# Joined down-projection of the last FFN: the paired matmuls regrouped into a high pass and a low pass, with a separate wait for each weight part

A Trainium2 kernel in raw Bass, reviewed for correctness before it was run.

## The reference

~~~python
import math
import jax, jax.numpy as jnp
from jax import lax
import numpy as np
D_MODEL = 1024
BATCH = 1
SEQ = 256
DEPTH = 2
N_MIXERS = 2
N_META = 16
D_FF = 2816
CONV_WIDTH = 3
HEAD_DIM = 64
V_DIM = 2 * HEAD_DIM
N_HEADS = D_MODEL // (2 * HEAD_DIM)
ROT_DIM = HEAD_DIM // 4
ROPE_THETA = 500000.0
Q_BLOCK = 128
FRONT_PAD = Q_BLOCK - N_META
N_CONV_LAYERS = (DEPTH + N_MIXERS - 1) // N_MIXERS
N_ATTN_LAYERS = DEPTH // N_MIXERS
NORM_EPS = 1e-6
SUBLN_EPS = 1e-5
NEG_INF = -1e30
def rms_norm(t, g, eps=NORM_EPS):
    t32 = t.astype(jnp.float32)
    t32 = t32 * lax.rsqrt(jnp.mean(t32 * t32, axis=-1, keepdims=True) + eps)
    return t32.astype(t.dtype) * g.astype(t.dtype)
def swiglu(h, w_gu, w_down):
    g, u = jnp.split(h @ w_gu, 2, axis=-1)
    return (jax.nn.silu(g) * u) @ w_down
def short_conv_mixer(h, w_in, conv_w, w_out):
    b, c, xt = jnp.split(h @ w_in, 3, axis=-1)
    u = c * xt
    u = lax.conv_general_dilated(
        u, conv_w[:, None, :].astype(u.dtype),
        window_strides=(1,), padding=((CONV_WIDTH - 1, 0),),
        dimension_numbers=('NWC', 'WIO', 'NWC'),
        feature_group_count=u.shape[-1])
    return (b * u) @ w_out
def partial_rope(t, cos, sin):
    half = ROT_DIM // 2
    t1 = t[..., :half]
    t2 = t[..., half:ROT_DIM]
    c = cos[None, :, None, None, :]
    s = sin[None, :, None, None, :]
    return jnp.concatenate([t1 * c - t2 * s, t1 * s + t2 * c, t[..., ROT_DIM:]], axis=-1)
def diff_attention_mixer(h, w_qkv, lam_p, subln_g, w_o, lambda_init):
    bsz, seq_len, d = h.shape
    dt = h.dtype
    q, k, v = jnp.split(h @ w_qkv, 3, axis=-1)
    q = q.reshape(bsz, seq_len, N_HEADS, 2, HEAD_DIM)
    k = k.reshape(bsz, seq_len, N_HEADS, 2, HEAD_DIM)
    v = v.reshape(bsz, seq_len, N_HEADS, V_DIM)
    pos = jnp.arange(seq_len, dtype=jnp.float32)
    inv_freq = ROPE_THETA ** (-jnp.arange(0, ROT_DIM, 2, dtype=jnp.float32) / ROT_DIM)
    ang = pos[:, None] * inv_freq[None, :]
    cos = jnp.cos(ang).astype(dt)
    sin = jnp.sin(ang).astype(dt)
    q = partial_rope(q, cos, sin)
    k = partial_rope(k, cos, sin)
    q = jnp.pad(q, ((0, 0), (FRONT_PAD, 0), (0, 0), (0, 0), (0, 0))).transpose(0, 2, 3, 1, 4)
    k = jnp.pad(k, ((0, 0), (FRONT_PAD, 0), (0, 0), (0, 0), (0, 0))).transpose(0, 2, 3, 1, 4)
    v = jnp.pad(v, ((0, 0), (FRONT_PAD, 0), (0, 0), (0, 0))).transpose(0, 2, 1, 3)
    lp = seq_len + FRONT_PAD
    lam32 = lam_p.astype(jnp.float32)
    lam = (jnp.exp(jnp.sum(lam32[0] * lam32[1])) - jnp.exp(jnp.sum(lam32[2] * lam32[3]))
           + lambda_init)
    scale = HEAD_DIM ** -0.5
    outs = []
    for j in range(lp // Q_BLOCK):
        q0, q1 = j * Q_BLOCK, (j + 1) * Q_BLOCK
        qb = q[:, :, :, q0:q1]
        kb = k[:, :, :, :q1]
        vb = v[:, :, :q1]
        s = jnp.einsum('bhcqd,bhckd->bhcqk', qb, kb).astype(jnp.float32) * scale
        qi = jnp.arange(q0, q1)[:, None]
        ki = jnp.arange(q1)[None, :]
        mask = (ki <= qi) & (ki >= FRONT_PAD)
        p = jax.nn.softmax(jnp.where(mask, s, NEG_INF), axis=-1)
        a = p[:, :, 0] - lam * p[:, :, 1]
        outs.append(jnp.einsum('bhqk,bhkv->bhqv', a.astype(dt), vb))
    o = jnp.concatenate(outs, axis=2)[:, :, FRONT_PAD:]
    o = rms_norm(o, subln_g, SUBLN_EPS) * (1.0 - lambda_init)
    o = o.transpose(0, 2, 1, 3).reshape(bsz, seq_len, d)
    return o @ w_o
def first_inputs(seed: int = 0) -> dict:
    key = jax.random.key(seed)
    ks = jax.random.split(key, 20)
    def nrm(k, shape, scale):
        return jax.random.normal(k, shape, jnp.float32) * scale
    def gains(k, shape):
        return 1.0 + nrm(k, shape, 0.02)
    D = D_MODEL
    return {
        'x': nrm(ks[0], (BATCH, SEQ, D), 1.0),
        'meta_tokens': nrm(ks[1], (N_META, D), 1.0),
        'ln_ffn1': gains(ks[2], (DEPTH, 2, D)),
        'ffn1_w_gu': nrm(ks[3], (DEPTH, D, 2 * D_FF), D ** -0.5),
        'ffn1_w_down': nrm(ks[4], (DEPTH, D_FF, D), D_FF ** -0.5),
        'ln_mix': gains(ks[5], (DEPTH, 2, D)),
        'conv_w_in': nrm(ks[6], (N_CONV_LAYERS, D, 3 * D), D ** -0.5),
        'conv_w': nrm(ks[7], (N_CONV_LAYERS, CONV_WIDTH, D), CONV_WIDTH ** -0.5),
        'conv_w_out': nrm(ks[8], (N_CONV_LAYERS, D, D), D ** -0.5),
        'attn_w_qkv': nrm(ks[9], (N_ATTN_LAYERS, D, 3 * D), D ** -0.5),
        'attn_lambda': nrm(ks[10], (N_ATTN_LAYERS, 4, HEAD_DIM), 0.1),
        'attn_subln_g': gains(ks[11], (N_ATTN_LAYERS, V_DIM)),
        'attn_w_o': nrm(ks[12], (N_ATTN_LAYERS, D, D), D ** -0.5),
        'ln_ffn2': gains(ks[13], (DEPTH, 2, D)),
        'ffn2_w_gu': nrm(ks[14], (DEPTH, D, 2 * D_FF), D ** -0.5),
        'ffn2_w_down': nrm(ks[15], (DEPTH, D_FF, D), D_FF ** -0.5),
    }
def first_block(x, meta_tokens, ln_ffn1, ffn1_w_gu, ffn1_w_down, ln_mix,
              conv_w_in, conv_w, conv_w_out, attn_w_qkv, attn_lambda,
              attn_subln_g, attn_w_o, ln_ffn2, ffn2_w_gu, ffn2_w_down):
    bsz = x.shape[0]
    meta = jnp.broadcast_to(meta_tokens.astype(x.dtype)[None], (bsz, N_META, x.shape[-1]))
    h = jnp.concatenate([meta, x], axis=1)
    for i in range(DEPTH):
        f = swiglu(rms_norm(h, ln_ffn1[i, 0]), ffn1_w_gu[i], ffn1_w_down[i])
        h = h + 0.5 * rms_norm(f, ln_ffn1[i, 1])
        hn = rms_norm(h, ln_mix[i, 0])
        j = i // N_MIXERS
        if i % N_MIXERS == 0:
            m = short_conv_mixer(hn, conv_w_in[j], conv_w[j], conv_w_out[j])
        else:
            lambda_init = 0.8 - 0.6 * math.exp(-0.3 * i)
            m = diff_attention_mixer(hn, attn_w_qkv[j], attn_lambda[j],
                                     attn_subln_g[j], attn_w_o[j], lambda_init)
        h = h + rms_norm(m, ln_mix[i, 1])
        f = swiglu(rms_norm(h, ln_ffn2[i, 0]), ffn2_w_gu[i], ffn2_w_down[i])
        h = h + 0.5 * rms_norm(f, ln_ffn2[i, 1])
    return h[:, N_META:]
DEPTH_2 = 1
D_MIX = D_MODEL
GLA_WIDTH = D_MIX // 2
GLA_HEADS = 4
GLA_DK = GLA_WIDTH // 2 // GLA_HEADS
GLA_DV = GLA_WIDTH // GLA_HEADS
GLA_RANK = 16
GLA_TAU = 16.0
GLA_CHUNK = 64
DSA_WIDTH = D_MIX - GLA_WIDTH
DSA_HEADS = 8
DSA_DH = DSA_WIDTH // DSA_HEADS
DSA_PATTERN = ((128, 1), (512, 4), (2048, 16))
DSA_BLOCK = 128
REL_BUCKETS = 32
REL_MAX_DIST = 2048
D_FF_2 = 4 * D_MODEL
EPS = 1e-6
NEG = -1e30
IN_SPLITS = (
    GLA_HEADS * GLA_DK,
    GLA_HEADS * GLA_DK,
    GLA_WIDTH,
    GLA_WIDTH,
    GLA_RANK,
    DSA_WIDTH,
    DSA_WIDTH,
    DSA_WIDTH,
)
D_IN = sum(IN_SPLITS)
def rmsnorm(x, g):
    xf = x.astype(jnp.float32)
    y = xf * lax.rsqrt(jnp.mean(xf * xf, axis=-1, keepdims=True) + EPS)
    return (y * g.astype(jnp.float32)).astype(x.dtype)
def t5_bucket(dist):
    max_exact = REL_BUCKETS // 2
    n = np.maximum(dist, 0)
    large = max_exact + (np.log(np.maximum(n, 1) / max_exact)
                         / math.log(REL_MAX_DIST / max_exact)
                         * (REL_BUCKETS - max_exact)).astype(np.int32)
    large = np.minimum(large, REL_BUCKETS - 1)
    return np.where(n < max_exact, n, large).astype(np.int32)
def gla_mixer(q, k, v, glog):
    B, S, H, dk = q.shape
    dv = v.shape[-1]
    C = GLA_CHUNK
    n = S // C
    f32 = jnp.float32
    q = (q.astype(f32) * dk ** -0.5).reshape(B, n, C, H, dk)
    k = k.astype(f32).reshape(B, n, C, H, dk)
    v = v.astype(f32).reshape(B, n, C, H, dv)
    b = jnp.cumsum(glog.astype(f32).reshape(B, n, C, H, dk), axis=2)
    b_last = b[:, :, -1]
    q_dec = q * jnp.exp(b)
    k_inv = k * jnp.exp(-b)
    k_end = k * jnp.exp(b_last[:, :, None] - b)
    causal = jnp.tril(jnp.ones((C, C), dtype=bool))
    att = jnp.einsum('bnihk,bnjhk->bnhij', q_dec, k_inv)
    att = jnp.where(causal, att, 0.0)
    o_intra = jnp.einsum('bnhij,bnjhv->bnihv', att, v)
    inc = jnp.einsum('bnjhk,bnjhv->bnhkv', k_end, v)
    def step(state, inp):
        decay, upd = inp
        return decay[..., None] * state + upd, state
    _, s_prev = lax.scan(step, jnp.zeros((B, H, dk, dv), f32),
                         (jnp.exp(b_last).swapaxes(0, 1), inc.swapaxes(0, 1)))
    s_prev = s_prev.swapaxes(0, 1)
    o_inter = jnp.einsum('bnihk,bnhkv->bnihv', q_dec, s_prev)
    return (o_intra + o_inter).reshape(B, S, H, dv)
def dilated_branch(q, k, v, rel_bias, window, dilation):
    B, S, H, Dh = q.shape
    L = DSA_BLOCK
    span = window // dilation
    unit = dilation * L
    Sp = -(-S // unit) * unit
    n = Sp // dilation
    nb = n // L
    f32 = jnp.float32
    def to_sub(t):
        t = jnp.pad(t, ((0, 0), (0, Sp - S), (0, 0), (0, 0)))
        return t.reshape(B, n, dilation, H, Dh).transpose(0, 2, 3, 1, 4)
    def band(t):
        tb = jnp.pad(t, ((0, 0), (0, 0), (0, 0), (L, 0), (0, 0))).reshape(B, dilation, H, nb + 1, L, Dh)
        return jnp.concatenate([tb[:, :, :, :-1], tb[:, :, :, 1:]], axis=4)
    qb = to_sub(q).reshape(B, dilation, H, nb, L, Dh)
    kb = band(to_sub(k))
    vb = band(to_sub(v))
    steps = L + np.arange(L)[:, None] - np.arange(2 * L)[None, :]
    in_band = (steps >= 0) & (steps <= span)
    key_idx = np.arange(nb)[:, None, None] * L + np.arange(2 * L)[None, None, :] - L
    mask = jnp.asarray(in_band[None] & (key_idx >= 0))
    bias = jnp.transpose(rel_bias[t5_bucket(steps * dilation)], (2, 0, 1)).astype(f32)
    s = jnp.einsum('bdhcqe,bdhcke->bdhcqk', qb, kb).astype(f32) + bias[:, None]
    s = jnp.where(mask, s, NEG)
    m = jnp.max(s, axis=-1, keepdims=True)
    p = jnp.exp(s - m)
    den = jnp.sum(p, axis=-1, keepdims=True)
    o = jnp.einsum('bdhcqk,bdhcke->bdhcqe', p, vb.astype(f32)) / den
    lse = (m + jnp.log(den))[..., 0]
    o = o.reshape(B, dilation, H, n, Dh).transpose(0, 3, 1, 2, 4).reshape(B, Sp, H, Dh)[:, :S]
    lse = lse.reshape(B, dilation, H, n).transpose(0, 3, 1, 2).reshape(B, Sp, H)[:, :S]
    return o, lse
def dilated_mixer(q, k, v, rel_bias):
    q = q * DSA_DH ** -0.5
    outs, lses = [], []
    for window, dilation in DSA_PATTERN:
        o, lse = dilated_branch(q, k, v, rel_bias, window, dilation)
        outs.append(o)
        lses.append(lse)
    w = jax.nn.softmax(jnp.stack(lses, axis=0), axis=0)
    return jnp.sum(w[..., None] * jnp.stack(outs, axis=0), axis=0)
def second_inputs(seed: int = 0) -> dict:
    key = jax.random.key(seed)
    ks = jax.random.split(key, 16)
    f32 = jnp.float32
    nrm = lambda k, shape, scale: jax.random.normal(k, shape, f32) * scale
    return {
        "x": jax.random.normal(ks[0], (BATCH, SEQ, D_MODEL), f32),
        "attn_norm_g": 1.0 + nrm(ks[1], (DEPTH_2, D_MODEL), 0.02),
        "w_in": nrm(ks[2], (DEPTH_2, D_MODEL, D_IN), D_MODEL ** -0.5),
        "gla_gate_w2": nrm(ks[3], (DEPTH_2, GLA_RANK, GLA_HEADS * GLA_DK), GLA_RANK ** -0.5),
        "gla_gate_b": nrm(ks[4], (DEPTH_2, GLA_HEADS * GLA_DK), 0.1),
        "gla_norm_g": 1.0 + nrm(ks[5], (DEPTH_2, GLA_WIDTH), 0.02),
        "rel_bias": nrm(ks[6], (REL_BUCKETS, DSA_HEADS), 0.1),
        "w_out": nrm(ks[7], (DEPTH_2, D_MIX, D_MODEL), D_MIX ** -0.5),
        "mlp_norm_g": 1.0 + nrm(ks[8], (DEPTH_2, D_MODEL), 0.02),
        "w_ff1": nrm(ks[9], (DEPTH_2, D_MODEL, D_FF_2), D_MODEL ** -0.5),
        "w_ff2": nrm(ks[10], (DEPTH_2, D_FF_2, D_MODEL), D_FF_2 ** -0.5),
        "final_norm_g": 1.0 + nrm(ks[11], (D_MODEL,), 0.02),
    }
def second_block(x, attn_norm_g, w_in, gla_gate_w2, gla_gate_b, gla_norm_g, rel_bias,
              w_out, mlp_norm_g, w_ff1, w_ff2, final_norm_g):
    B, S, _ = x.shape
    split_at = [int(i) for i in np.cumsum(IN_SPLITS)[:-1]]
    h = x
    for l in range(DEPTH_2):
        nx = rmsnorm(h, attn_norm_g[l])
        proj = jnp.einsum('bsd,dp->bsp', nx, w_in[l])
        gq, gk, gv, gr, glow, dq, dk_, dv_ = jnp.split(proj, split_at, axis=-1)
        gate_pre = (jnp.einsum('bsr,rk->bsk', glow, gla_gate_w2[l]) + gla_gate_b[l]).astype(jnp.float32)
        glog = jax.nn.log_sigmoid(gate_pre) / GLA_TAU
        o_a = gla_mixer(gq.reshape(B, S, GLA_HEADS, GLA_DK),
                        gk.reshape(B, S, GLA_HEADS, GLA_DK),
                        gv.reshape(B, S, GLA_HEADS, GLA_DV),
                        glog.reshape(B, S, GLA_HEADS, GLA_DK))
        o_a = o_a * lax.rsqrt(jnp.mean(o_a * o_a, axis=-1, keepdims=True) + EPS)
        o_a = o_a * gla_norm_g[l].astype(jnp.float32).reshape(GLA_HEADS, GLA_DV)
        o_a = o_a.reshape(B, S, GLA_WIDTH) * jax.nn.silu(gr.astype(jnp.float32))
        o_b = dilated_mixer(dq.reshape(B, S, DSA_HEADS, DSA_DH),
                            dk_.reshape(B, S, DSA_HEADS, DSA_DH),
                            dv_.reshape(B, S, DSA_HEADS, DSA_DH),
                            rel_bias).reshape(B, S, DSA_WIDTH)
        mixed = jnp.concatenate([o_a, o_b], axis=-1).astype(h.dtype)
        h = h + jnp.einsum('bsm,md->bsd', mixed, w_out[l])
        nm = rmsnorm(h, mlp_norm_g[l])
        a = jnp.square(jax.nn.relu(jnp.einsum('bsd,df->bsf', nm, w_ff1[l])))
        h = h + jnp.einsum('bsf,fd->bsd', a, w_ff2[l])
    return rmsnorm(h, final_norm_g)
def setup_inputs(seed=0):
    out = dict(first_inputs(seed))
    for name, value in second_inputs(seed + 1).items():
        if name != "x":
            out[name + "_2"] = value
    return out
def reference(
    x, meta_tokens, ln_ffn1, ffn1_w_gu, ffn1_w_down, ln_mix, conv_w_in, conv_w, conv_w_out,
    attn_w_qkv, attn_lambda, attn_subln_g, attn_w_o, ln_ffn2, ffn2_w_gu, ffn2_w_down,
    attn_norm_g_2, w_in_2, gla_gate_w2_2, gla_gate_b_2, gla_norm_g_2, rel_bias_2, w_out_2,
    mlp_norm_g_2, w_ff1_2, w_ff2_2, final_norm_g_2,
):
    x = first_block(
        x, meta_tokens, ln_ffn1, ffn1_w_gu, ffn1_w_down, ln_mix, conv_w_in, conv_w, conv_w_out,
        attn_w_qkv, attn_lambda, attn_subln_g, attn_w_o, ln_ffn2, ffn2_w_gu, ffn2_w_down,
    )
    return second_block(
        x, attn_norm_g_2, w_in_2, gla_gate_w2_2, gla_gate_b_2, gla_norm_g_2, rel_bias_2,
        w_out_2, mlp_norm_g_2, w_ff1_2, w_ff2_2, final_norm_g_2,
    )
_drawn_inputs = setup_inputs
def setup_inputs(seed=0):
    import zlib
    import numpy as np
    out = dict(_drawn_inputs(seed))
    spreads = {}
    factors = {'attn_subln_g': 4.401,
     'ln_ffn2': 2.945,
     'attn_norm_g_2': 5.919,
     'gla_gate_b_2': 5.355,
     'gla_norm_g_2': 21.641,
     'rel_bias_2': 64.294,
     'mlp_norm_g_2': 14.701,
     'final_norm_g_2': 2.677}
    for name, (base, spread) in spreads.items():
        noise = np.random.default_rng([zlib.crc32(name.encode()), seed]).standard_normal(out[name].shape)
        drawn = base * np.exp(spread * noise) if base else spread * noise
        out[name] = __import__('jax').numpy.asarray(drawn.astype(out[name].dtype))
    for name, factor in factors.items():
        out[name] = (out[name] * factor).astype(out[name].dtype)
    return out
~~~

## The kernel before

This version passed the check below.

Parts that the change does not touch are left out, as marked.

~~~python
import math
from contextlib import ExitStack
import numpy as np
import concourse.bass as bass
from concourse import mybir
F32 = mybir.dt.float32
F32R = mybir.dt.float32r
BF16 = mybir.dt.bfloat16
ALU = mybir.AluOpType
ACT = mybir.ActivationFunctionType
AX = mybir.AxisListType
P = 128
D = 1024
KD = D // P
META = 16
SEQ = 256
T = META + SEQ
D_FF = 2816
KF = D_FF // P
D_FF2 = 4096
KF2 = D_FF2 // P
HEADS = 8
QT = SEQ // P
LAMBDA_INIT = 0.8 - 0.6 * math.exp(-0.3 * 1)
NORM_EPS, SUBLN_EPS = 1e-6, 1e-5
NEG = -1e30
ROT_HALF = 8
GLA_HEADS, GLA_CHUNK, GLA_TAU = 4, 64, 16.0
LN_EXP_SET = "natural_log_exp_and_others"
GU_T, DN_T, TRI_T, PROJ_T, FF_T = 2 * KD, KF, 3 * KD, 2 * KD, 2 * KD
RAW, SPLIT = 4, 2
PIECES = ((0, 1), (1, 2), (2, 4), (4, 6), (6, 8))
GROUPS = 4
GROUP = P // GROUPS
SLOT = TRI_T * P
GU_N, DN_N, TRI_N, PROJ_N, FF1_N, FF2_N = KF, KD, KD, KD // 2, KF2 // 2, 2 * KD
STREAM = [
# ... lines 38 to 46 left out
FIRST = {}
WIDTH = []
# ... lines 49 to 51 left out
BLOCKS = len(WIDTH)
COL = {}
# ... lines 54 to 60 left out
PARAMS = _at
OUT_TILES = ([(k, m) for k in range(KD - 1) for m in range(6)] + [(k, 6) for k in range(4)]
             + [(KD - 1, m) for m in range(6)] + [(k, 6) for k in range(4, KD)] + [(k, 7) for k in range(KD)])
SWAP = [*range(ROT_HALF, 2 * ROT_HALF), *range(ROT_HALF), *range(2 * ROT_HALF, 32)]
# ... lines 65 to 95 left out
def two_blocks(nc, w, params_h, squares, rope_mask, onehot, weight, w_glow, gate_w, rel_bias, out):
    with ExitStack() as ctx:
        def sb(name, shape, dt=F32, at=ctx):
            return at.enter_context(nc.sbuf_tensor(name, shape, dt))
        def sem(name):
            return ctx.enter_context(nc.semaphore(name))
# ... lines 102 to 204 left out
        GQ, GK, GV, GR = 0, 2, 4, 8
        DQ, DK, DV = 12, 13, 14
        g_ke = proj[:, GV:GV + 4, :].rearrange("p (t c) s -> p t c s", t=2)
        g_att = proj[:, GQ:GQ + 4, :].rearrange("p a s -> p (a s)").rearrange("p (n i) -> p n i", n=8)
        by_dist_dram = nc.dram_tensor("by_dist_dram", [HEADS, 512], F32, kind="Internal").ap()
        ps = ctx.enter_context(nc.psum_tensor("ps", [P, 8, 512], F32))
        SUM = 6
# ... lines 212 to 266 left out
        GU_CREDIT, F_CREDIT, CV_CREDIT = 4, 4, 2
        SUB = [("ffn", "ffn1_pre0", "ffn1_post0", 0), ("conv", "mix_pre0", "mix_post0", None),
               ("ffn", "ffn2_pre0", "ffn2_post0", 1), ("ffn", "ffn1_pre1", "ffn1_post1", 2),
               ("attn", "mix_pre1", "mix_post1", None), ("ffn", "ffn2_pre1", "ffn2_post1", 3)]
        ENTER = ["gu0", "conv_in", "gu1", "gu2", "qkv", "gu3", "mix_in", "ff1"]
        STATE_BANK = (6, 7, 5)
        APART = (0, 1, 2, 3, 5)
        TO_GU = (1, 2)
        AHEAD = 4
        IN_THIRDS = (1, 4, 6)
        FIRST_SQUARES = 4
        SCORE_BANK, TURN_BANK, D_OUT_BANK = 2, 4, 5
        MIX_BANK = (0, 1, 6, 7)
        O_BANK, MEAN_BANK, SPREAD_BANK = 6, 5, 4
        VALUE_BANK = {1: 3}
        OUT_PIECES = ((0, 2), (2, 4), (4, 6), (6, 7), (7, 8))
# ... lines 283 to 285 left out
        def w_piece(q):
            a, b = PIECES[q]
            slot = a // (KD // 2)
            return slot, slice((a - slot * KD // 2) * 4 * P, (b - slot * KD // 2) * 4 * P)
        def piece(tiles, q):
            slot, cols = w_piece(q)
            return tiles[slot][:, cols]
# ... lines 293 to 308 left out
        def loop(eng, count, body, first=0, peel=0):
# ... lines 310 to 316 left out
            for i in range(first + rounds * 4, count):
                body(i, i % 4)
        def scores_at(t, c=None):
            keys = META + P * (t + 1)
            at = 0 if t == 1 else T
# ... lines 322 to 341 left out
        def _(sp):
            for name, count, tiles in STREAM:
                n0 = FIRST[name]
                def load(i, j):
                    slot = (n0 + j) % RAW
                    if not (isinstance(i, int) and n0 + i < RAW):
                        sp.wait_ge(lo_ready, i + (n0 - RAW + 1))
                    src = w[name][i, :, :] if isinstance(i, int) else w[name][bass.ds(i, 1), :, :].rearrange("a p c -> (a p) c")
                    sp.dma_start(w_raw[slot][:, 0:tiles * P], src).then_inc(landed[slot], 16)
                if n0 == 0:
                    for q in range(len(PIECES)):
                        slot, cols = w_piece(q)
                        sp.dma_start(w_raw[slot][:, cols], w[name][slot, :, cols]).then_inc(piece_landed[q], 16)
                        if q > 0:
                            sp.dma_start(*h_piece(q)).then_inc(h_landed[q], 16)
# ... lines 357 to 402 left out
        def _(act):
            def split_hi(n, j, width):
                act.wait_ge(landed[j], (n // 4 + 1) * 16 if isinstance(n, int) else n * 4 + (16 - 4 * j))
                if not (isinstance(n, int) and n < SPLIT):
                    act.wait_ge(block_used, n - (SPLIT - 1))
                act.activation(w_hi[j % SPLIT][:, 0:width], w_raw[j][:, 0:width], ACT.Copy).then_inc(hi_ready, 1)
            def first_hi(q):
                act.wait_ge(piece_landed[q], 16)
                act.activation(piece(w_hi, q), piece(w_raw, q), ACT.Copy).then_inc(piece_sem(piece_hi, hi_ready, q)[0], 1)
            def next_hi(name, count, i, j):
                n0 = FIRST[name]
# ... lines 414 to 426 left out
            def last_third_hi(q):
                n = FIRST[ENTER[q]] + 1
                act.activation(w_hi[n % SPLIT][:, 2 * KD * P:3 * KD * P], w_raw[n % 4][:, 2 * KD * P:3 * KD * P], ACT.Copy)\
                   .then_inc(hi_ready, 1)
            def root(s, c0, bank, summed, count):
                act.wait_ge(summed, count)
# ... lines 433 to 448 left out
            def third_hi(name):
# ... lines 450 to 453 left out
                act.activation(w_hi[n % SPLIT][:, KD * P:2 * KD * P], w_raw[n % 4][:, KD * P:2 * KD * P], ACT.Copy)\
                   .then_inc(hi_ready, 1)
            def pre_parts(q, c0, gain):
                for n, k in enumerate(order(q)):
# ... lines 458 to 504 left out
            def hidden(name, f, c0):
                n0, width = FIRST[name], T - c0
                def silu(i, j):
                    act.wait_ge(gu_scaled, i * 2 + (2 * KF * f + 1 + GU_CREDIT))
                    act.activation(gate[j % 2][:, 0:width], gate[j % 2][:, 0:width], ACT.Silu).then_inc(act_ready, 1)
                def hidden_hi(i, j):
                    act.wait_ge(hid_ready, i + (KF * f + 1))
                    act.activation(hid_hi[:, bass.ds(i * T + c0, width)], up[j % 2][:, 0:width], ACT.Copy)\
                       .then_inc(hid_hi_ready, 1)
# ... lines 514 to 547 left out
            def convolution():
                n0 = FIRST["conv_in"]
                def out_hi_half(s):
# ... lines 551 to 555 left out
                    act.activation(w_hi[n % SPLIT][:, cols], w_raw[n % 4][:, cols], ACT.Copy)\
                       .then_inc(hi_ready if s else left_hi_ready, 1)
                def step(i, j, last=False):
                    if last:
# ... lines 560 to 661 left out
            def gu_hi_half(s):
                n = FIRST["gu3"]
                cols = slice(s * KD * P, (s + 1) * KD * P)
                if s == 0:
                    act.wait_ge(landed[n % 4], (n // 4 + 1) * 16)
                    act.wait_ge(block_used, n - (SPLIT - 1))
                act.activation(w_hi[n % SPLIT][:, cols], w_raw[n % 4][:, cols], ACT.Copy).then_inc(hi_ready if s else left_gu_hi, 1)
            def out_squares(u, gain):
                n0 = FIRST["attn_out"]
# ... lines 671 to 697 left out
            def mixers():
# ... lines 699 to 756 left out
                def mix_hi_half(s):
# ... lines 758 to 762 left out
                    act.activation(w_hi[n % SPLIT][:, cols], w_raw[n % 4][:, cols], ACT.Copy)\
                       .then_inc(hi_ready if s else left_mix_hi, 1)
                exponentials(0)
                next_hi("mix_in", TRI_N, 6, 2)
# ... lines 767 to 792 left out
            def wide_hidden():
                def step(i, j):
                    if not isinstance(i, int) or i > 1:
                        next_hi("ff1", FF1_N, i, j)
                    act.wait_ge(hid_ready, i + (4 * KF + 1))
                    act.activation(hid_hi[:, bass.ds(i * 2 * SEQ, 2 * SEQ)], hid[j % 2][:, :], ACT.Copy)\
                       .then_inc(hid_hi_ready, 1)
# ... lines 800 to 873 left out
        def _(dve):
            def split_lo(n, j, width):
                dve.wait_ge(hi_ready, n + 1)
                dve.tensor_tensor(w_lo[j % SPLIT][:, 0:width], w_raw[j][:, 0:width],
                                  w_hi[j % SPLIT][:, 0:width].bitcast(F32), ALU.subtract).then_inc(lo_ready, 1)
            def next_lo(name, count, i, j):
                n0 = FIRST[name]
# ... lines 881 to 885 left out
            def first_lo(q):
                dve.wait_ge(*piece_sem(piece_hi, hi_ready, q))
                dve.tensor_tensor(piece(w_lo, q), piece(w_raw, q), piece(w_hi, q).bitcast(F32),
                                  ALU.subtract).then_inc(piece_sem(piece_lo, lo_ready, q)[0], 1)
            def root(s, c0, bank):
                dve.wait_ge(r0_ready, s + 1)
# ... lines 892 to 932 left out
            def copy_groups(q, c0):
                dve.wait_ge(h_sq_grouped, q + 1)
                dve.tensor_scalar(h_sum[:, c0:T], ps[:, SUM + 1, c0:T], 1.0 / GROUP, None, ALU.mult).then_inc(h_sq_copied, 1)
            def third_lo(f, name, part):
                n = FIRST[name] + 2
                cols = slice(part * KD * P, (part + 1) * KD * P)
                dve.wait_ge(hi_ready if part else gate_hi_ready, n + 1 if part else f + 1)
                dve.tensor_tensor(w_lo[n % SPLIT][:, cols], w_raw[n % 4][:, cols], w_hi[n % SPLIT][:, cols].bitcast(F32),
                                  ALU.subtract).then_inc(lo_ready if part else gate_lo_ready, 1)
            def qkv_lo(i, a, b):
                n = FIRST["qkv"] + i
                cols = slice(a * KD * P, b * KD * P)
                dve.wait_ge(hi_ready, n + 1)
                mm = dve.tensor_tensor(w_lo[n % SPLIT][:, cols], w_raw[n % 4][:, cols], w_hi[n % SPLIT][:, cols].bitcast(F32),
                                       ALU.subtract)
                if b != 2:
                    mm.then_inc(lo_ready if b == 3 else left_lo_ready, 1)
            def lows_apart(u, c0, gain):
                for n in range(4):
# ... lines 952 to 972 left out
            def half_lo(name, i, part):
                n = FIRST[name] + i
                cols = slice(part * KD * P, (part + 1) * KD * P)
                dve.wait_ge(hi_ready, n + 1)
                dve.tensor_tensor(w_lo[n % SPLIT][:, cols], w_raw[n % 4][:, cols], w_hi[n % SPLIT][:, cols].bitcast(F32),
                                  ALU.subtract).then_inc(lo_ready if part else left_second if i == 1 else left_fourth, 1)
            def third_third(name, a, b):
                n = FIRST[name] + 2
                cols = slice(a * KD * P, b * KD * P)
                dve.wait_ge(hi_ready, n + 1)
                dve.tensor_tensor(w_lo[n % SPLIT][:, cols], w_raw[n % 4][:, cols], w_hi[n % SPLIT][:, cols].bitcast(F32),
                                  ALU.subtract).then_inc(lo_ready if b == 3 else left_third, 1)
            def third_of_second(part):
                n = FIRST["qkv"] + 1
                cols = slice(part * KD * P, (part + 1) * KD * P)
                dve.wait_ge(hi_ready if part == 2 else two_thirds, n + 1 if part == 2 else IN_THIRDS.index(4) + 1)
                dve.tensor_tensor(w_lo[n % SPLIT][:, cols], w_raw[n % 4][:, cols], w_hi[n % SPLIT][:, cols].bitcast(F32),
                                  ALU.subtract).then_inc(lo_ready if part == 2 else second_thirds, 1)
            def pre_root(q, s, c0, f, name):
                if q == 0:
# ... lines 993 to 1039 left out
            def hidden(name, f, c0):
                width = T - c0
                def take(i, j):
                    dve.wait_ge(block_used, 2 if isinstance(i, int) and i == 0 and f == 0 else i + (FIRST[name] + 1))
                    if not isinstance(i, int) or i >= 2:
                        dve.wait_ge(hid_lo_ready, i + (KF * f - 1))
                    bank = AHEAD if isinstance(i, int) and i == 0 else 2 * (j % 2)
                    dve.tensor_tensor(gate[j % 2][:, 0:width], rstd[:, c0:T], ps[:, bank, c0:T], ALU.mult)\
# ... lines 1048 to 1050 left out
                def times_gate(i, j):
                    t = up[j % 2][:, 0:width]
                    dve.wait_ge(act_ready, i + (KF * f + 1))
                    dve.wait_ge(gu_scaled, i * 2 + (2 * KF * f + 2 + GU_CREDIT))
                    dve.tensor_tensor(t, t, gate[j % 2][:, 0:width], ALU.mult).then_inc(hid_ready, 1)
                def hidden_lo(i, j):
                    at = i * T + c0
                    dve.wait_ge(hid_hi_ready, i + (KF * f + 1))
                    dve.tensor_tensor(hid_lo[:, bass.ds(at, width)], up[j % 2][:, 0:width],
                                      hid_hi[:, bass.ds(at, width)].bitcast(F32), ALU.subtract).then_inc(hid_lo_ready, 1)
# ... lines 1061 to 1099 left out
            def out_joined(name, u, next_gain):
# ... lines 1101 to 1103 left out
                for i in range(DN_N - 1):
# ... lines 1105 to 1107 left out
                    dve.wait_ge(f_copied, i + 1)
                    dve.tensor_tensor(both, other, both, ALU.add).then_inc(f_joined, 1)
                    next_lo(name, DN_N, i, i)
                    add_square(u, i, i % 2, META)
                    if i == 1:
                        lows_apart(u, META, next_gain)
            def convolution():
# ... lines 1115 to 1117 left out
                def out_lo_half(s):
                    n = FIRST["conv_out"] + 1
                    cols = slice(s * KD * P, (s + 1) * KD * P)
                    dve.wait_ge(hi_ready if s else left_hi_ready, n + 1 if s else 1)
                    mm = dve.tensor_tensor(w_lo[n % SPLIT][:, cols], w_raw[n % 4][:, cols], w_hi[n % SPLIT][:, cols].bitcast(F32),
                                           ALU.subtract)
                    if s:
                        mm.then_inc(lo_ready, 1)
                def step(i, j, last=False):
                    b = 3 * (j % 2)
# ... lines 1128 to 1160 left out
            def heads():
# ... lines 1162 to 1192 left out
                def maxima(i):
# ... lines 1194 to 1199 left out
                    dve.wait_ge(max_step, 3 * i + 2)
                    dve.tensor_scalar(small[:, 8 + o:12 + o], small[:, 24:28], -1.0, None, ALU.mult).then_inc(max_step, 1)
                def difference(i):
                    o = 4 * (i % 2)
# ... lines 1204 to 1209 left out
                    dve.wait_ge(rs_step, 2 * i + 1)
                    dve.tensor_scalar(cl, small[:, 17 + o:20 + o:2], small[:, 4:5], None, ALU.mult).then_inc(rs_step, 1)
                    for t in range(QT):
                        keys = META + P * (t + 1)
                        dve.tensor_scalar(a_sb[:, t, 0:keys], s_exp[:, i % 2, t, 0, 0:keys],
                                          small[:, 16 + o + 2 * t:17 + o + 2 * t], None, ALU.mult).then_inc(a_step, 1)
                    dve.wait_ge(rs_step, 2 * i + 2)
                    for t in range(QT):
# ... lines 1218 to 1238 left out
                def lambdas():
# ... lines 1240 to 1242 left out
                    c = COL["subln"]
                    dve.tensor_scalar(small[:, 5:6], par[:, c:c + 1], 1.0 - LAMBDA_INIT, None, ALU.mult).then_inc(lam_step, 1)
                for i in range(HEADS + 3):
                    if 2 <= i - 1 < HEADS:
# ... lines 1247 to 1278 left out
            def out_gains(u, gain):
# ... lines 1280 to 1285 left out
                def scale(m):
                    dve.wait_ge(f_sq_ready, KD * u + (m | 1) + 1)
                    g = COL[gain] + m
                    dve.tensor_scalar(fx[:, m, META:T], out_at(m), par[:, g:g + 1], None, ALU.mult).then_inc(f_ready, 1)
                def gu_lo_half(s):
                    n = FIRST["gu3"]
                    cols = slice(s * KD * P, (s + 1) * KD * P)
                    dve.wait_ge(hi_ready if s else left_gu_hi, n + 1 if s else 1)
                    dve.tensor_tensor(w_lo[n % SPLIT][:, cols], w_raw[n % 4][:, cols], w_hi[n % SPLIT][:, cols].bitcast(F32),
                                      ALU.subtract).then_inc(lo_ready if s else left_gu_lo, 1)
                for m in range(6):
                    add(m)
# ... lines 1298 to 1410 left out
            def biased(c):
# ... lines 1412 to 1428 left out
                n = 8 + 4 * (c % 2)
                dve.tensor_scalar(small[:, n:n + 4], small[:, 24:28], -1.0, None, ALU.mult).then_inc(d_max_step, 1)
            def normalised(c):
                d, n = d_s[c % 2], 16 + 4 * (c % 2)
# ... lines 1433 to 1444 left out
            def mix_lo_half(s):
                n = FIRST["mix_out"] + 3
                cols = slice(s * KD * P, (s + 1) * KD * P)
                dve.wait_ge(hi_ready if s else left_mix_hi, n + 1 if s else 1)
                dve.tensor_tensor(w_lo[n % SPLIT][:, cols], w_raw[n % 4][:, cols], w_hi[n % SPLIT][:, cols].bitcast(F32),
                                  ALU.subtract).then_inc(lo_ready if s else left_mix_lo, 1)
            def dilated():
                gated_out(0)
# ... lines 1453 to 1497 left out
            def wide_hidden():
                def step(i, j):
# ... lines 1500 to 1509 left out
                    elif i != 1:
                        next_lo("ff1", FF1_N, max(i, 1), max(j, 1) if i < 2 else j)
                    dve.wait_ge(hid_hi_ready, i + (4 * KF + 1))
                    dve.tensor_tensor(hid_lo[:, bass.ds(i * 2 * SEQ, 2 * SEQ)], t,
                                      hid_hi[:, bass.ds(i * 2 * SEQ, 2 * SEQ)].bitcast(F32), ALU.subtract)\
# ... lines 1515 to 1518 left out
            def second_lo(q):
# ... lines 1520 to 1523 left out
                for a, b in ((0, 2), (2, 3)):
                    cols = slice(a * KD * P, b * KD * P)
                    dve.wait_ge(two_thirds if a == 0 else hi_ready, IN_THIRDS.index(q) + 1 if a == 0 else n + 1)
                    mm = dve.tensor_tensor(w_lo[n % SPLIT][:, cols], w_raw[n % 4][:, cols], w_hi[n % SPLIT][:, cols].bitcast(F32),
                                           ALU.subtract)
                mm.then_inc(lo_ready, 1)
            dve.memset(small[:, 30:31], 0.0).then_inc(gu_scaled, GU_CREDIT)
            dve.memset(eps_col, NORM_EPS).then_inc(eps_ready, 1)
# ... lines 1532 to 1543 left out
            for u, (kind, pre, post, f) in enumerate(SUB):
# ... lines 1545 to 1566 left out
                if u != 3 and u not in TO_GU:
                    second_lo(u + 1)
            pre_root(6, s, META, None, "mix_in")
            s += 1
            gated()
            dilated()
            for m in range(KD + 3):
                if m < KD:
                    mix_residual(m)
                if m >= 3:
                    lo_part(7, m - 3, META, "mlp_norm")
            second_lo(7)
            pre_root(7, s, META, 4, "ff1")
            s += 1
            wide_hidden()
            n0 = FIRST["ff2"]
            for m in range(KD):
                dve.wait_ge(block_used, n0 + 2 * m + 1)
                if m == KD - 1:
                    copy_groups(8, META)
                if 2 * m + 2 < FF2_N:
                    next_lo("ff2", FF2_N, 2 * m, 2 * m % 4)
                dve.wait_ge(block_used, n0 + 2 * m + 2)
                residual(m, m, 7)
                if 2 * m + 3 < FF2_N:
                    next_lo("ff2", FF2_N, 2 * m + 1, (2 * m + 1) % 4)
            dve.wait_ge(h_ready, 8 * KD)
            root(s, META, SUM)
            dve.wait_ge(final_gained, KD - 1)
            for a, b in OUT_PIECES[:-1]:
                dve.tensor_tensor(fx[:, a:b, META:T], fx[:, a:b, META:T],
                                  rstd[:, META:T].unsqueeze(1).broadcast_to([P, b - a, SEQ]), ALU.mult).then_inc(out_ready, 1)
            k = KD - 1
            g = COL["final_norm"] + k
            dve.scalar_tensor_tensor(out=fx[:, k, META:T], in0=h[:, k, META:T], scalar=par[:, g:g + 1],
                                     in1=rstd[:, META:T], op0=ALU.mult, op1=ALU.mult).then_inc(out_ready, 1)
        @block.tensor
        def _(pe):
            def product(out_ap, slot, t0, tiles, hi, lo, start=True, stop=True, before=None, step=1):
                for k in range(tiles):
                    if before:
                        before(k)
                    cols = slice((t0 + k) * P, (t0 + k + 1) * P)
                    first, last = start and k == 0, stop and k == tiles - 1
                    pe.matmul(out_ap, w_hi[slot][:, cols], hi(k), start=first, stop=False)
                    pe.matmul(out_ap, w_hi[slot][:, cols], lo(k), start=False, stop=False)
                    mm = pe.matmul(out_ap, w_lo[slot][:, cols], hi(k), start=False, stop=last)
                return mm
            def paired_product(bank, slot, t0, tiles, pair, start=True, stop=True, before=None):
                both = ps[:, bank, :].rearrange("p (a s) -> p a s", a=2)
                for k in range(tiles):
                    if before:
                        before(k)
                    cols = slice((t0 + k) * P, (t0 + k + 1) * P)
                    pe.matmul(both, w_hi[slot][:, cols], pair(k), start=start and k == 0, stop=False)
                    mm = pe.matmul(both[:, 0, :], w_lo[slot][:, cols], pair(k)[:, 0, :], start=False, stop=stop and k == tiles - 1)
                return mm
            def x_parts(c0):
                return (lambda k: x_hi[:, k, c0:T]), (lambda k: x_lo[:, k, c0:T])
            def split_ready(n0, i):
                pe.wait_ge(lo_ready, i + (n0 + 1))
            def group_squares(q, c0, count=KD):
                for n, k in enumerate(order(q)[:count]):
                    g = GROUP * (n % GROUPS)
                    pe.wait_ge(h_sq_ready, KD * q + n + 1 if q > 0 else KD)
                    mm = pe.matmul(ps[g:g + GROUP, SUM + 1, c0:T], ones[:, 0:GROUP], fx[:, k, c0:T],
                                   start=n < GROUPS, stop=n + GROUPS >= count, tile_position=(0, g))
                mm.then_inc(h_sq_grouped, 1)
            def sum_groups(q, c0):
                pe.wait_ge(h_sq_copied, q + 1)
                pe.matmul(ps[:, SUM, c0:T], ones[:, :], h_sum[:, c0:T], start=True, stop=q < 8).then_inc(h_sq_summed, 1)
            def first_block(q, n0, parts, ahead=()):
                split_ready(n0, 0)
                if ahead:
                    pe.wait_ge(hi_ready, n0 + 2)
                apart = q - 1 in APART
                for n, k in enumerate(order(q)):
                    now = [(s, o, c) for s, (o, c) in enumerate(parts) if not (apart and k < 2 and s < 2)]
                    pe.wait_ge(x_hi_ready, KD * q + n + 1)
                    for s, o, c in now:
                        cols = slice((s * KD + k) * P, (s * KD + k + 1) * P)
                        pe.matmul(o, w_hi[0][:, cols], x_hi[:, k, c:T], start=n == 0 and not (apart and s < 2), stop=False)
                        pe.matmul(o, w_lo[0][:, cols], x_hi[:, k, c:T], start=False, stop=False)
                    pe.wait_ge(x_lo_ready, KD * q + n + 1)
                    for s, o, c in now:
                        cols = slice((s * KD + k) * P, (s * KD + k + 1) * P)
                        mm = pe.matmul(o, w_hi[0][:, cols], x_lo[:, k, c:T], start=False,
                                       stop=n == (KD - 3 if apart and s < 2 else KD - 1))
                    if n == (KD - 3 if apart and len(parts) == 2 else KD - 1):
                        mm.then_inc(block_used, 1)
                    for s, (o, c) in enumerate(ahead):
                        cols = slice((s * KD + k) * P, (s * KD + k + 1) * P)
                        pe.matmul(o, w_hi[1][:, cols], x_hi[:, k, c:T], start=n == 0, stop=False)
                        if s == 0:
                            pe.matmul(o, w_hi[1][:, cols], x_lo[:, k, c:T], start=False, stop=False)
            def second_block(q, n0, outs, c0, ahead=(), late=False):
                if q in IN_THIRDS:
                    pe.wait_ge(two_thirds, IN_THIRDS.index(q) + 1)
                else:
                    pe.wait_ge(hi_ready, n0 + 2)
                if not late:
                    group_squares(q, c0)
                for s, o in enumerate(outs):
                    if q in IN_THIRDS and s == 2:
                        pe.wait_ge(hi_ready, n0 + 2)
                    if s == 1 and q - 1 in APART and q - 1 not in TO_GU:
                        pe.wait_ge(apart_scaled, 2 * (APART.index(q - 1) + 1))
# ... lines 1674 to 1685 left out
                for s, o in enumerate(outs):
                    if q - 1 in TO_GU:
                        pe.wait_ge(lo_ready if s else left_second, n0 + 2 if s else q - 1)
                    for k in range(KD):
                        cols = slice((s * KD + k) * P, (s * KD + k + 1) * P)
                        mm = pe.matmul(o, w_lo[1][:, cols], x_hi[:, k, c0:T], start=False, stop=k == KD - 1)
                mm.then_inc(block_used, 1)
            def opening_blocks():
                outs = [ps[:, bank, 0:T] for bank in (AHEAD, AHEAD + 1, 2, 3)]
                for k in range(KD):
                    slot = k // (KD // 2)
                    tile_at = lambda s: slice((k % (KD // 2) * 4 + s) * P, (k % (KD // 2) * 4 + s + 1) * P)
                    for i, (a, b) in enumerate(PIECES):
                        if k == a:
                            pe.wait_ge(*piece_sem(piece_lo, lo_ready, i))
                    pe.wait_ge(x_hi_ready, k + 1)
                    if k == KD - 1:
# ... lines 1703 to 1712 left out
            def hidden(name, f, q, c0):
# ... lines 1714 to 1718 left out
                    ahead = ((ps[:, 2, c0:T], c0), (ps[:, 3, c0:T], c0))
                    first_block(q, n0, [(ps[:, AHEAD, c0:T], c0), (ps[:, AHEAD + 1, c0:T], c0)], ahead)
                    second_block(q, n0, [ps[:, 2, c0:T], ps[:, 3, c0:T]], c0, ahead)
                def step(i, j):
                    if isinstance(i, int) and i == 2:
                        pe.wait_ge(gate_lo_ready, f + 1)
                    else:
                        split_ready(n0, i)
                    if not isinstance(i, int) or i >= 3:
                        pe.wait_ge(gu_scaled, i * 2 + (2 * KF * f + 2))
                    product(ps[:, 2 * (j % 2), c0:T], j % 2, 0, KD, hi, lo)
                    if isinstance(i, int) and i == 2:
                        split_ready(n0, i)
                    product(ps[:, 2 * (j % 2) + 1, c0:T], j % 2, KD, KD, hi, lo).then_inc(block_used, 1)
                def fourth(out, s):
                    for k in range(KD):
                        cols = slice((s * KD + k) * P, (s * KD + k + 1) * P)
                        pe.matmul(out, w_hi[1][:, cols], hi(k), start=k == 0, stop=False)
                        pe.matmul(out, w_hi[1][:, cols], lo(k), start=False, stop=False)
                    pe.wait_ge(lo_ready if s else left_fourth, n0 + 4 if s else f)
                    for k in range(KD):
                        cols = slice((s * KD + k) * P, (s * KD + k + 1) * P)
                        mm = pe.matmul(out, w_lo[1][:, cols], hi(k), start=False, stop=k == KD - 1)
                    return mm
                if q - 1 in TO_GU:
                    pe.wait_ge(apart_scaled, 2 * (APART.index(q - 1) + 1))
                    step(2, 2)
                    pe.wait_ge(hi_ready, n0 + 4)
                    pe.wait_ge(gu_scaled, 2 * KF * f + 8)
                    fourth(ps[:, 2, c0:T], 0)
                    fourth(ps[:, 3, c0:T], 1).then_inc(block_used, 1)
                    loop(pe, GU_N, step, first=4)
                else:
                    step(2, 2)
                    loop(pe, GU_N, step, first=3)
            def down(name, f, u, c0):
                n0 = FIRST[name]
                hi = lambda k: hid_hi[:, k * T + c0:(k + 1) * T]
                lo = lambda k: hid_lo[:, k * T + c0:(k + 1) * T]
                def step(i, j):
                    split_ready(n0, i)
                    pe.wait_ge(f_ready, i + (KD * u + 1))
                    before = (lambda k: pe.wait_ge(hid_lo_ready, KF * f + k + 1) if k >= KF - 4 else None) if j == 0 else None
                    product(ps[:, j, c0:T], j % 2, 0, KF, hi, lo, before=before).then_inc(block_used, 1)
                def step_joined(i):
                    split_ready(n0, i)
                    pe.wait_ge(f_ready, i + (KD * u + 1))
                    before = (lambda k: pe.wait_ge(hid_lo_ready, KF * f + k + 1) if k >= KF - 4 else None) if i == 0 else None
                    paired_product(i % 4, i % 2, 0, KF, lambda k: hid_parts[:, :, k * T + META:(k + 1) * T], before=before)\
                        .then_inc(block_used, 1)
                if f == 3:
                    for i in range(DN_N - 1):
                        step_joined(i)
                    step(DN_N - 1, (DN_N - 1) % 4)
                else:
                    loop(pe, DN_N, step)
            def keep_warm(u):
                warm = y_hi[:, 0, :] if u == 1 else z_hi[:, 0, :] if u == 4 else hid_hi[:, first_col(u):T]
                for _ in range(4 if u in APART else 22):
                    pe.matmul(ps[:, 2 if u in APART else 5, 0:warm.shape[-1]], warm[:, 0:P], warm, start=True, stop=True)
            def sum_squares(u, c0):
                pe.wait_ge(sumsq_ready, KD * (u + 1))
                for bank, a, b in halves(c0):
                    pe.matmul(ps[:, bank, a:b], ones[:, :], sumsq[:, a:b], start=True, stop=False)
                for i, (bank, a, b) in enumerate(halves(c0)):
                    if i:
                        pe.wait_ge(f_sq_ready, KD * (u + 1))
                    else:
                        pe.wait_ge(half_sq_ready, u + 1)
                    last = out_sq[:, KD - 1, a - META:b - META] if u == 4 else square[(KD - 1) % 2][:, a:b]
                    pe.matmul(ps[:, bank, a:b], ones[:, :], last, start=False, stop=True).then_inc(sumsq_summed if i else half_summed, 1)
                if u in APART:
                    products_apart(u)
                keep_warm(u)
            def products_apart(u):
                split_ready(FIRST[ENTER[u + 1]], 0)
                pe.wait_ge(apart_lo, 4 * (APART.index(u) + 1))
                pe.wait_ge(f_ready, KD * u + 7 + F_CREDIT)
                for part, (bank, at) in enumerate(zip(apart_banks(u), (0, 6))):
                    for k in range(2):
                        for s in range(2):
                            cols, c = slice((s * KD + k) * P, (s * KD + k + 1) * P), entry_at(u + 1, s)
                            o, hi, lo = ps[:, bank + s, 0:T - c], x_hi[:, at + k, c:T], x_lo[:, at + k, c:T]
                            pe.matmul(o, w_hi[0][:, cols], hi, start=k == 0, stop=False)
                            pe.matmul(o, w_hi[0][:, cols], lo, start=False, stop=False)
                            mm = pe.matmul(o, w_lo[0][:, cols], hi, start=False, stop=part == 1 and k == 1)
                mm.then_inc(apart_done, 1)
            def convolution(q):
                n0 = FIRST["conv_in"]
                hi, lo = x_parts(0)
                first_block(q, n0, [(ps[:, s, 0:T], 0) for s in range(3)])
                def step(i, j):
                    b = 3 * (j % 2)
                    if isinstance(i, int) and i == 2:
                        pe.wait_ge(left_third, 1)
                    else:
                        split_ready(n0, i)
                    if not isinstance(i, int) or i >= 2:
                        pe.wait_ge(cv_u_ready, i - 1 + CV_CREDIT)
                    for s in range(3):
                        if isinstance(i, int) and i == 2 and s == 1:
                            split_ready(n0, i)
                        mm = product(ps[:, b + s, 0:T], j % 2, s * KD, KD, hi, lo)
                    mm.then_inc(block_used, 1)
# ... lines 1823 to 1847 left out
            def heads(q):
# ... lines 1849 to 1931 left out
                for i in range(1, HEADS):
# ... lines 1933 to 1936 left out
                    else:
# ... lines 1938 to 1947 left out
                        pe.wait_ge(lam_step, 1)
                        pe.matmul(ps[:, 7, 0:2], ones[:, :], small[:, 0:2], start=True, stop=True).then_inc(part_done, 2)
                        part(i, 1)
                        part(i, 2)
# ... lines 1952 to 2202 left out
            def wide_down():
                n0 = FIRST["ff2"]
                half = KF2 // 2
                for i in range(FF2_N):
# ... lines 2207 to 2210 left out
                    if i == 0:
                        pe.wait_ge(hid_lo_ready, 4 * KF + FF1_N - 2)
                    if i == 1:
                        pe.wait_ge(hid_lo_ready, 4 * KF + FF1_N)
                    if s == 0:
                        pe.wait_ge(h_ready, 7 * KD + max(0, m - 3))
# ... lines 2217 to 2220 left out
                pe.wait_ge(h_sq_ready, KD * 9)
                pe.matmul(ps[:, SUM, META:T], ones[:, :], fx[:, KD - 1, META:T], start=False, stop=True).then_inc(h_sq_summed, 1)
            pe.wait_ge(ones_ready, 1)
            for _ in range(15):
# ... lines 2225 to 2251 left out
def kernel(**inputs):
# ... lines 2253 to 2298 left out
    dram = lambda name, v: nc.dram_tensor(name, v.shape, F32, kind="ExternalInput").ap()
    w = {name: dram(f"w_{name}", v) for name, v in arrays.items()}
    s = {name: dram(name, v) for name, v in small.items()}
    out = nc.dram_tensor("out", (D, SEQ), F32, kind="ExternalOutput").ap()
# ... lines 2303 to 2307 left out
~~~

## The change

The joined down-projection multiplies each high weight tile with both halves of the hidden activations, and each low weight tile with the high half only. The change runs all 22 high-tile matmuls of a block first, then all 22 low-tile matmuls. Of the two weight semaphores, PE then needs only `hi_ready` to begin a block and asks for `lo_ready` halfway through. The Vector engine's subtraction that makes the low weights can therefore overlap the first half of the block.

~~~diff
--- before.py
+++ after.py
@@ -1611,16 +1611,19 @@
                     pe.matmul(out_ap, w_hi[slot][:, cols], hi(k), start=first, stop=False)
                     pe.matmul(out_ap, w_hi[slot][:, cols], lo(k), start=False, stop=False)
                     mm = pe.matmul(out_ap, w_lo[slot][:, cols], hi(k), start=False, stop=last)
                 return mm
-            def paired_product(bank, slot, t0, tiles, pair, start=True, stop=True, before=None):
+            def paired_product(bank, slot, t0, tiles, pair, n, before=None):
                 both = ps[:, bank, :].rearrange("p (a s) -> p a s", a=2)
+                tile_at = lambda k: slice((t0 + k) * P, (t0 + k + 1) * P)
+                pe.wait_ge(hi_ready, n + 1)
                 for k in range(tiles):
                     if before:
                         before(k)
-                    cols = slice((t0 + k) * P, (t0 + k + 1) * P)
-                    pe.matmul(both, w_hi[slot][:, cols], pair(k), start=start and k == 0, stop=False)
-                    mm = pe.matmul(both[:, 0, :], w_lo[slot][:, cols], pair(k)[:, 0, :], start=False, stop=stop and k == tiles - 1)
+                    pe.matmul(both, w_hi[slot][:, tile_at(k)], pair(k), start=k == 0, stop=False)
+                pe.wait_ge(lo_ready, n + 1)
+                for k in range(tiles):
+                    mm = pe.matmul(both[:, 0, :], w_lo[slot][:, tile_at(k)], pair(k)[:, 0, :], start=False, stop=k == tiles - 1)
                 return mm
             def x_parts(c0):
                 return (lambda k: x_hi[:, k, c0:T]), (lambda k: x_lo[:, k, c0:T])
             def split_ready(n0, i):
@@ -1760,12 +1763,11 @@
                     pe.wait_ge(f_ready, i + (KD * u + 1))
                     before = (lambda k: pe.wait_ge(hid_lo_ready, KF * f + k + 1) if k >= KF - 4 else None) if j == 0 else None
                     product(ps[:, j, c0:T], j % 2, 0, KF, hi, lo, before=before).then_inc(block_used, 1)
                 def step_joined(i):
-                    split_ready(n0, i)
                     pe.wait_ge(f_ready, i + (KD * u + 1))
                     before = (lambda k: pe.wait_ge(hid_lo_ready, KF * f + k + 1) if k >= KF - 4 else None) if i == 0 else None
-                    paired_product(i % 4, i % 2, 0, KF, lambda k: hid_parts[:, :, k * T + META:(k + 1) * T], before=before)\
+                    paired_product(i % 4, i % 2, 0, KF, lambda k: hid_parts[:, :, k * T + META:(k + 1) * T], n0 + i, before=before)\
                         .then_inc(block_used, 1)
                 if f == 3:
                     for i in range(DN_N - 1):
                         step_joined(i)
~~~

## The check

The check is the build for the chip, then a run in the instruction-level simulator with its race detector on. The run must end, and the outputs must be finite and agree with the reference within bounds. The ways it can end:

A. it passes
B. a data race: two accesses to the same memory (SBUF, PSUM or DRAM) that nothing orders, a PSUM bank conflict among them
C. a semaphore race: a wait that different increments can meet, or an increment or clear that is not ordered with a wait and can change what the wait sees
D. deadlock or hang: instructions wait on each other for ever, whether the build finds the cycle, the simulator stops, or the run times out
E. NaN or inf turns up in an output or on the way
F. wrong values: finite, but they differ from the reference by more than the check allows
G. a read of memory that was never written or still holds another tile's data, or an access out of bounds
H. the build refuses the kernel: no space, an operand or instruction that the hardware rules do not allow, or a check of the builder such as low-precision accumulation
I. the chip stops the program with an error

## The review, before the run

**Call and shapes.** `step_joined` passes `n0 + i` as `n`, and the signature matches. The only visible caller is `step_joined`, so dropping `start` and `stop` looks safe. Tile slices are unchanged.

**Accumulation.** The k=0 high matmul has `start=True` and covers all 512 columns of the bank. Every low matmul adds to columns 0–255 with `start=False`, and the last one has `stop`. The same products are summed in another order, so numerics are safe.

**Weight slots.** `split_hi` waits for `block_used` ≥ n-1 before overwriting `w_hi[n % 2]`. `block_used` is still incremented by the last low matmul, after every high read. `split_lo` waits for `hi_ready` n+1, so it inherits that order. PE and DVE both reading `w_hi` is harmless.

**Semaphore counts.** DVE already uses `hi_ready` ≥ n+1 as the sign that block n's high part is whole. ACT alone raises `hi_ready` and DVE alone raises `lo_ready`, once per block in order, and the change adds no increment, so none can satisfy these waits early.

**Deadlock.** Low block i+2 is made after join i, which needs only PE's block i. For block 0, the `hid_lo_ready` waits now precede the `lo_ready` wait. Neither `hidden_lo` nor the low split of down block 0 needs PE to finish that block.

**Hidden operand.** In block 0, tiles k<18 carry no `hid_lo_ready` wait.
- PE's last gate/up block, i=21, waited for `gu_scaled` ≥ 2·21+2+2·KF·f. Less the credit of 4, that means blocks 0–19 were scaled.
- `take(19)` itself waited for `hid_lo_ready` ≥ 18+KF·f, so `hidden_lo` 0–17 are done. That is exactly k<18, so the reads are safe without `lo_ready`.

**PSUM banks, down blocks 1–6.** During block 0, PE waits for all 22 `hid_lo_ready` counts, so every gate/up bank has been read before block 1. For i≥4, `f_ready` ≥ 40+i+1 with credit 4 means block i-4 was consumed. These look safe.

**PSUM bank 0, down block 0.** This is the least trusted place.
- Gate/up block 20 has j=0 and writes its gate to bank 0. DVE reads it in `take(20)`: `dve.tensor_tensor(gate[j % 2]..., rstd..., ps[:, bank, c0:T], ALU.mult)`. Down block 0 then writes bank 0 with `start=True`.
- PE's `gu_scaled` wait at block 21 covers only up to block 19, so it does not order `take(20)`.
- `f_ready` ≥ 41 is already met by 4+40 from earlier sublayers. It orders nothing here.
- The first `hid_lo_ready` wait comes at k=18, after 18 matmuls into the bank.
- The old `split_ready(n0, 0)` could close this gap through DVE program order, if `take(20)` stands before the low split of the block two ahead. That wait now comes after the high pass.
- The replacement, `hi_ready` ≥ n0+1, comes from ACT. `split_hi` waits only for the weight load and for `block_used`, meaning PE finished block 20. It does not mean DVE has read block 20.
- It would be enough if ACT ran `silu(20)` before that split, because `silu` waits for the gate's `gu_scaled`. ACT's step order in `hidden` is not shown. ACT's `wide_hidden` calls `next_hi` first, which suggests the split comes first here too.

In time, PE spends 48 matmuls on block 21, so the DVE read very likely finishes first and the values would be right. A detector that demands a semaphore chain would still report the matmul write against the DVE read. The Trainium skill's PSUM page says to guard PSUM by bank and quadrant with semaphores, since the hardware does not arbitrate.

Chances: A 40, B 49, C 2, D 3, E 0.5, F 2, G 1, H 2, I 0.5.
Forecast: B.

## The result

The version failed with a data race.

~~~text
PsumBankConflict: PSUM bank conflict (core 0): PE WRITE(ps) and the earlier DVE READ(ps) both use PSUM bank 0, partitions 0-31, and nothing orders them: the earlier instruction is DVE instruction #1032 and engine PE is only synchronized with DVE instructions through #1030. Two engines may not access one 2048-byte PSUM bank within the same 32-partition quadrant at the same time, reads included and whether or not their bytes overlap (here partitions 0-127 on DVE and 0-127 on PE): the bank is one single-ported RAM per partition and the hardware does not arbitrate. On trn2 the NEFF runs to completion and NRT reports TRAINIUM_NC_ERROR_TYPE_PSUM_COLLISION (NRT_EXEC_COMPLETED_WITH_ERR, code 1004), a colliding read can return corrupted data and a colliding Activation or DVE write is mostly dropped; measured for every pairing of a PE write, an Activation read or write and a DVE read or write in one block, clean across quadrants and across banks. Order the two with a semaphore wait, or put them on different banks. (neuron-cc's scheduler fences such pairs, in a pass concourse does not run; Tile serializes the accesses to each PSUM bank.)
Prior Instruction I-4793 : DVE TensorTensor wait:S[hid_lo_ready]>=85 out=[dt.float32@gate0_set:[[272, 128], [1, 256]]] in=[dt.float32@rstd_set+16:[[272, 128], [1, 256]], dt.float32@ps_set+16:[[4096, 128], [1, 256]]] op=AluOpType.mult  update:S[gu_scaled]++1
Current Instruction I-10792 :  PE Matmult wait:S[hi_ready]>=137 out=[dt.float32@ps_set:[[4096, 128], [1, 512]]] in=[dt.float32r@hid_parts_set+16:[[16384, 128], [8192, 2], [1, 256]], dt.float32r@w_hi0_set:[[3072, 128], [1, 128]]] start_tensor_calc=True stop_tensor_calc=False tile_size=(128, 128) tile_position=(0, 0) 
~~~

## The repair

A later version passed the same check. Against the failing version:

~~~diff
--- before.py
+++ after.py
@@ -1758,18 +1758,20 @@
                 n0 = FIRST[name]
                 hi = lambda k: hid_hi[:, k * T + c0:(k + 1) * T]
                 lo = lambda k: hid_lo[:, k * T + c0:(k + 1) * T]
                 def step(i, j):
                     split_ready(n0, i)
                     pe.wait_ge(f_ready, i + (KD * u + 1))
                     before = (lambda k: pe.wait_ge(hid_lo_ready, KF * f + k + 1) if k >= KF - 4 else None) if j == 0 else None
                     product(ps[:, j, c0:T], j % 2, 0, KF, hi, lo, before=before).then_inc(block_used, 1)
                 def step_joined(i):
+                    if i == 0:
+                        pe.wait_ge(gu_scaled, GU_CREDIT + 2 * KF * (f + 1) - 2)
                     pe.wait_ge(f_ready, i + (KD * u + 1))
                     before = (lambda k: pe.wait_ge(hid_lo_ready, KF * f + k + 1) if k >= KF - 4 else None) if i == 0 else None
                     paired_product(i % 4, i % 2, 0, KF, lambda k: hid_parts[:, :, k * T + META:(k + 1) * T], n0 + i, before=before)\
                         .then_inc(block_used, 1)
                 if f == 3:
                     for i in range(DN_N - 1):
                         step_joined(i)
                     step(DN_N - 1, (DN_N - 1) % 4)
                 else:
~~~

## Why

**What was removed.** Before the change, `step_joined` opened with `split_ready(n0, i)`, a wait on `lo_ready`. DVE raises that semaphore after making the low weights. It guarded `w_lo`, and it also carried a second order through DVE's program order. Once the low split of the down projection's block 0 is done, every DVE instruction in front of it is done too, including reads of old PSUM banks. The change replaces it at the block's start with `pe.wait_ge(hi_ready, n + 1)`, raised by ACT, and asks for `lo_ready` only after 22 matmuls into the bank.

**The two instructions.**
- The earlier one waits for `hid_lo_ready` >= 85. In `take` the wait is `i + (KF * f - 1)`; with f = 3 that is i + 65, so i = 20. Its bank is `2 * (j % 2)` = 0, and it multiplies `rstd` with bank 0 into `gate0`, as printed.
- The current one is a PE matmul with `start_tensor_calc=True` over 512 columns of bank 0. It waits for `hi_ready` >= 137 and reads the first tile of `w_hi0`. This is k = 0 of the joined down projection. `i % 4` allows i = 0 or 4. It must be i = 0, because block 0 ends with `hid_lo_ready` >= 88, and that count already implies the read was done.

**What PE knew.**
- At gate/up block 21, PE waits for `gu_scaled` >= 42 + 134 = 176. Less the credit of 4 this is 172 = 132 + 40, so both reads of blocks 0 to 19 of this sublayer are done. The gate read of block 20 makes the count 177.
- `f_ready` >= 41 was met by the credit of 4 and the 40 from earlier sublayers.
- `split_hi` waits for the weight load and for `block_used`, which says PE finished a block. It does not say that DVE read the result.
- ACT's `silu(20)` does wait for 177. Had it stood before the high split of block 136 in ACT's order, `hi_ready` >= 137 would have carried it. The tool's "only synchronized with DVE instructions through #1030", against #1032, says that nothing did.
- In block 0 the `hid_lo_ready` waits begin at k = 18, after the first write. The k = 18 wait is for 85, the same count that `take(20)` itself waits for. By data flow alone, the first of these waits that implies `take(20)` is the one at k = 20, for 87.

**The repair.** The line `pe.wait_ge(gu_scaled, GU_CREDIT + 2 * KF * (f + 1) - 2)` gives 4 + 176 - 2 = 178, both reads of gate/up block 20. The count of 177 would cover bank 0; 178 also covers the up read in bank 1. The condition `if i == 0` is enough, since later blocks follow `hid_lo_ready` >= 88, which implies every gate and up read. The wait is a true order from the reader to the writer, so it cures the race. It leaves `lo_ready` in the middle of the block, so the intended overlap stays possible. The repair has no other changed line. The regrouping into two passes and the dropped `start` and `stop` arguments remain in the passing version, so neither is a fault by itself.

**Not settled.** DVE's instruction order between `take(20)` and the low split of block 136 is inferred from the earlier version passing. What #1030 and #1031 are is not shown. A repair with 177 was not run.

## On a chip

It can do harm: the Trainium skill's PSUM page says the hardware does not arbitrate such a pair, the run ends with status 1004, and a colliding read mostly gets wrong data. Whether the two really overlap in time on a chip was not run. PE has block 21's 48 matmuls in between, but `take(20)` itself waits on a trip through ACT (`hid_lo_ready` >= 85), so nothing guarantees that DVE finishes first.

## The review in hindsight

The review named the exact pair and chose the right letter. The deciding step was to ask what `split_ready(n0, 0)` had ordered besides `w_lo`, and then to test each remaining wait against `take(20)`: `gu_scaled` reaches only block 19, `f_ready` is already met, and `split_hi` "waits only for the weight load and for `block_used`". It also said rightly what would have rescued the kernel, `silu(20)` before the split on ACT, and judged the likely order from `wide_hidden`. The tool's message bears that out.

There is one small gap. "In time, PE spends 48 matmuls on block 21, so the DVE read very likely finishes first" leaves out that `take(20)` waits for `hid_lo_ready` >= 85, a round through ACT and back. The estimate therefore rests on less than it seems, though the forecast did not depend on it.

## What to carry to other kernels

When a wait is moved later or swapped for one from another engine, list everything the old wait ordered through its producer's program order, not only the buffer it is named for. For each PSUM bank written next, find the last reader by trip number and show a count that includes that read. A semaphore saying that a matmul block is finished says nothing about whether its result has been read out. Here a wait on the reader's own semaphore at the first reuse, with a count that includes the read, restored that order and left the `lo_ready` wait in the middle of the block.
